# A change to a kernel

A Trainium2 kernel in Tile. Each change is traced through the code before it is run; then its result is given, and at the end why.

## The inputs

From the reference program:

~~~python
D_MODEL = 1024
BATCH = 1
SEQ = 256
DEPTH = 2
GRID_W = 64
CTX_LEN = 256
NORM_EPS = 1e-6
N_BRANCH = 3
D_BRANCH = D_MODEL
D_RNN = D_BRANCH
LRU_BLOCKS = 8
LRU_BLOCK_W = D_RNN // LRU_BLOCKS
LRU_C = 8.0
RNN_CONV = 4
D_HYENA = D_BRANCH
HYENA_ORDER = 2
HYENA_SHORT = 3
HYENA_BANDS = 16
HYENA_EMB = 2 * HYENA_BANDS + 1
HYENA_FFN = 64
HYENA_MIN_DECAY = 3.07
HYENA_MAX_DECAY = 15.35
D_SSM = D_BRANCH
SSM_HEAD_DIM = 64
SSM_HEADS = D_SSM // SSM_HEAD_DIM
SSM_GROUPS = 2
SSM_STATE = 128
SSM_CONV = 4
SSM_CHUNK = 128
D_XBC = D_SSM + 2 * SSM_GROUPS * SSM_STATE
D_FF = -(-8 * D_MODEL // (3 * 256)) * 256
IN_SIZES = (D_RNN, D_RNN, (HYENA_ORDER + 1) * D_HYENA, D_SSM, D_XBC + 2 * SSM_HEADS, N_BRANCH * D_MODEL)
D_IN = sum(IN_SIZES)
kernel_name = 'hybrid_rglru_hyena_ssd_prefix_block'
~~~

The reference program's inputs, by name, type and shape:

~~~text
x: float32 [1, 256, 1024]
c: float32 [1, 1024]
ctx: float32 [1, 256, 1024]
c_ctx: float32 [1024]
w_mod: float32 [2, 1024, 6144]
b_mod: float32 [2, 6144]
norm_mix: float32 [2, 1024]
norm_ffn: float32 [2, 1024]
w_in: float32 [2, 1024, 10784]
rnn_conv_w: float32 [2, 4, 1024]
rnn_conv_b: float32 [2, 1024]
rnn_gate_a_w: float32 [2, 2, 8, 128, 128]
rnn_gate_a_b: float32 [2, 2, 1024]
rnn_gate_x_w: float32 [2, 2, 8, 128, 128]
rnn_gate_x_b: float32 [2, 2, 1024]
rnn_lambda: float32 [2, 2, 1024]
hy_short_w: float32 [2, 3, 3072]
hy_short_b: float32 [2, 3072]
hy_w1: float32 [2, 33, 64]
hy_b1: float32 [2, 64]
hy_w2: float32 [2, 64, 64]
hy_b2: float32 [2, 64]
hy_w3: float32 [2, 64, 4096]
hy_freq: float32 [2, 64]
hy_decay: float32 [2, 4096]
hy_bias: float32 [2, 2, 1024]
ssm_conv_w: float32 [2, 4, 1536]
ssm_conv_b: float32 [2, 1536]
ssm_a_log: float32 [2, 2, 16]
ssm_dt_bias: float32 [2, 2, 16]
ssm_d: float32 [2, 16]
ssm_norm: float32 [2, 1024]
w_branch: float32 [2, 3, 1024, 1024]
w_out: float32 [2, 1024, 1024]
w_up: float32 [2, 1024, 5632]
w_down: float32 [2, 2816, 1024]
final_norm: float32 [1024]
~~~

## The kernel

This version passes the check below. Parts that the changes do not touch are left out, as marked.

~~~python
import math
from contextlib import ExitStack
import numpy as np
import concourse.bass as bass
import concourse.tile as tile
from concourse import mybir
F32 = mybir.dt.float32
F32R = mybir.dt.float32r
AF = mybir.ActivationFunctionType
ALU = mybir.AluOpType
PSUM = bass.MemoryType.PSUM
DRAM = bass.MemoryType.DRAM
UNIT_LAGS = ((2, 2, 2), (4, 4, 6))
R_LAG = 40
LATE = 3
FILT_LAG = (1, 2)
MODSTEP = 3
PREP_LAG = 8
NB = ((0, 0, 5), (1, 2, 2), (2, 2, 2))
HX = {2: (0,), 4: (1,), 6: (2,)}
P = 128
DEPTH = 2
NEG = -1.0e30
DEBUG = False
SPLIT_LAG = 4
D = 1024
KT = D // P
NTOK = 256
T = 2 * NTOK
GW = 64
GR = NTOK // GW
EPS = 1e-6
NFF = 22
FF_PARTS = ((0, 8), (8, 8), (16, 6))
LRU_C = 8.0
MT_RX, MT_RG, MT_Z, MT_P1, MT_P2, MT_SZ, MT_X, MT_B, MT_C, MT_GT, MT_DT = 0, 8, 16, 24, 32, 40, 48, 56, 58, 60, 84
NMT = 85
COLS = (
# ... lines 39 to 44 left out
COL_OFF = {}
# ... lines 46 to 49 left out
NCOL = _o
TABLES = {AF.Exp: "exp", AF.Tanh: "exp", AF.Sigmoid: "sigmoid", AF.Sqrt: "sqrt", AF.Gelu_apprx_tanh: "gelu",
          AF.Silu: "silu", AF.Sin: "sin"}
class Flow:
    def __init__(self, blk):
        self.b = blk
        self.tiles = []
        self.pos = self.ndma = self.nsplit = 0
        self.gens = []
        self.res = {}
        self.raw = {}
        self.split = {}
        self.held = set()
    def add(self, key, src, spans, n, kt=KT, need=None):
        self.tiles.append((key, src, spans, n, kt, need))
    def spawn(self, gen):
        self.gens.append([gen, 0])
        return gen
    def mark(self, key, val=True):
        self.res[key] = val
# ... lines 70 to 94 left out
    def gens_step(self):
        for g in list(self.gens):
            w = g[1]
            if isinstance(w, int):
                if w > 1:
                    g[1] = w - 1
                    continue
            elif w not in self.res:
                continue
            while True:
                if not isinstance(w, int):
                    val = self.res[w]
                else:
                    val = None
                if w in self.held:
                    self.held.discard(w)
                try:
                    w = g[0].send(val)
                except StopIteration:
                    self.gens.remove(g)
                    break
                w = 1 if w is None else w
                g[1] = w
                if isinstance(w, int) or w not in self.res:
                    break
    def busy(self, gens):
        live = [g[0] for g in self.gens]
        return any(g in live for g in gens)
    def drain(self, gens):
        n = 0
        if DEBUG:
            print("drain", self.b.l, self.pos, [(g[0].__name__, g[1]) for g in self.gens])
        while self.busy(gens):
            self.gens_step()
            n += 1
            assert n < 1000, [g[1] for g in self.gens]
        if DEBUG:
            print('   steps', n)
# ... lines 133 to 167 left out
    def run(self, key):
        while True:
            k = self.tiles[self.pos][0]
            self.tile()
            if k == key:
                return
class Block:
    def __init__(self, tc, a, out, es):
        self.tc = tc
        self.nc = tc.nc
        self.a = a
        self.out = out
        self.es = es
        self.f = Flow(self)
        self.ring = (3, 2)
        self.l = 0
        self.table, self.before, self.group = None, [], []
    def pool(self, name, bufs=1, space=None, es=None):
        es = es or self.es
        if space is None:
            return es.enter_context(self.tc.tile_pool(name=name, bufs=bufs))
        return es.enter_context(self.tc.tile_pool(name=name, bufs=bufs, space=space))
    @staticmethod
    def t(pool, shape, tag, dt=F32, bufs=None):
        return pool.tile(list(shape), dt, tag=tag, name=tag, bufs=bufs)
    def mm(self, out, lhsT, rhs, start=True, stop=True):
        self.nc.tensor.matmul(out=out, lhsT=lhsT, rhs=rhs, start=start, stop=stop)
    def tr(self, out, in_):
        n = in_.shape[0]
        self.nc.tensor.transpose(out, in_, self.ident[0:n, 0:n])
    def act(self, out, in_, func=AF.Identity, bias=None, scale=None):
        kw = {}
        if bias is not None:
            kw["bias"] = bias
        if scale is not None:
            kw["scale"] = scale
        ins = self.nc.scalar.activation(out=out, in_=in_, func=func, **kw).ins
        table = TABLES.get(func)
        if table is None:
            return
        if table != self.table:
            self.table, self.before, self.group = table, self.group, []
        for name in self.group[:1] or self.before:
            self.tc.add_manual_dep(ins, name,
                                   mybir.DependencyInfo(mybir.DependencyClass.NoSync, mybir.DependencyReason.DATA),
                                   reason="activation table order")
        self.group.append(ins.name)
    def tt(self, out, in0, in1, op, eng=None):
        (eng or self.nc.vector).tensor_tensor(out=out, in0=in0, in1=in1, op=op)
    def stt(self, out, in0, scalar, in1, op0, op1):
        self.nc.vector.scalar_tensor_tensor(out=out, in0=in0, scalar=scalar, in1=in1, op0=op0, op1=op1)
    def ts(self, out, in0, s1, op0, s2=None, op1=None):
        if op1 is None:
            self.nc.vector.tensor_scalar(out=out, in0=in0, scalar1=s1, scalar2=None, op0=op0)
        else:
            self.nc.vector.tensor_scalar(out=out, in0=in0, scalar1=s1, scalar2=s2, op0=op0, op1=op1)
    def col(self, name, i=0, n=1, rows=P):
        o, w = COL_OFF[name]
        return self.pp[:rows, o + i:o + i + n]
    def pc(self):
        return self.t(self.ps_c, [P, T], "c")
    def setup(self):
        nc, a, t = self.nc, self.a, self.t
        self.cp = self.pool("cp")
        self.base = self.pool("base")
        self.ps_mm = self.pool("ps_mm", 3, PSUM)
        self.ps_a = self.pool("ps_a", 2, PSUM)
        self.ps_b = self.pool("ps_b", 1, PSUM)
        self.ps_c = self.pool("ps_c", 2, PSUM)
        self.dram = self.pool("dram", 1, DRAM)
        cp = self.cp
# ... lines 239 to 241 left out
        nc.sync.dma_start(out=ident, in_=a["ident"])
        ones = t(cp, [P, P], "ones")
        nc.vector.memset(ones, 1.0)
        epsc = t(cp, [P, 1], "epsc")
        nc.vector.memset(epsc, EPS)
        self.ident, self.ones, self.epsc = ident, ones, epsc
        silc = t(cp, [P, KT, 32], "silc")
        nc.vector.memset(silc, 0.0)
        self.act(silc[:, :, 0:2].rearrange("p k s -> p s k"), cs.rearrange("p (s k) -> p s k", s=2), AF.Silu)
        self.silc = silc
        misc = t(cp, [P, 4], "misc")
        nc.gpsimd.dma_start(out=misc, in_=a["misc"])
        self.tneg = misc[:, 0:2]
        self.maska = misc[:, 2:3]
        identr = t(cp, [P, P], "identr", F32R)
# ... lines 257 to 259 left out
        for l in range(DEPTH):
            pp = t(cp, [P, NCOL], f"pp{l}")
            nc.gpsimd.dma_start(out=pp, in_=a["cols"][l])
            modt = t(cp, [P, 6, KT, 2], f"modt{l}")
            self.pps.append(pp)
            self.modts.append(modt)
    def add_in(self, mt, key, lo=0, perm=False):
        spans = [(lo, T)]
# ... lines 268 to 270 left out
        for s, e in spans:
            cm = perm and s >= NTOK
            def pick(name, s=s, e=e, cm=cm):
                def f(k):
                    v = getattr(self, name)[:, k, s:e]
                    return v.rearrange("p (r w) -> p w r", r=GR) if cm else v
                return f
            view = (lambda o: o.rearrange("p (w r) -> p w r", r=GR)) if cm else (lambda o: o)
            out.append((s - lo, e - lo, view, pick("hhi"), pick("hlo")))
        self.f.add(key, self.a["w_in"][self.l, mt], out, T - lo)
    def add_plain(self, key, src, n, rhi, rlo, kt=KT, need=None, cut=False):
        spans = [(0, n, lambda o: o, rhi, rlo)]
        if cut and n > NTOK:
            spans = [(s, s + NTOK, lambda o: o, lambda k, s=s: rhi(k)[:, s:s + NTOK], lambda k, s=s: rlo(k)[:, s:s + NTOK])
                     for s in range(0, n, NTOK)]
        self.f.add(key, src, spans, n, kt, need)
    def mods(self, l, qs):
        todo = [(q, k) for q in qs for k in range(KT)]
        sts = []
        def load(i):
            if i < len(todo):
                st = self.t(self.wm, [P, KT * P], "wm", bufs=self.nwm)
                self.wmq.dma_start(out=st, in_=self.a["w_mod"][l, todo[i][0], todo[i][1]])
                sts.append(st)
        ahead = self.nwm - 1
        for i in range(ahead):
            load(i)
        yield 2 * self.modstep
        for i, (q, k) in enumerate(todo):
            load(i + ahead)
            if k == 0:
                ps = self.t(self.ps_b, [P, T], "b")
            for j in range(4):
                self.mm(ps[32 * j:32 * j + 32, 0:256], self.silc[:, k], sts[i][:, 256 * j:256 * j + 256],
                        start=(k == 0), stop=(k == KT - 1))
            yield self.modstep
            if k == KT - 1:
                row = self.t(self.base, [P, 256], "btmp", bufs=3)
                self.act(row, ps[:, 0:256])
                yield self.modstep
                pt = self.t(self.ps_b, [P, T], "b")
                for h in range(2):
                    self.tr(pt[:, h * P:h * P + P], row[:, h * P:h * P + P])
                o, _ = COL_OFF["b_mod"]
                bm = self.pps[l][:, o + q * KT:o + q * KT + KT]
                for h in range(2):
                    src = pt[:, h * P:h * P + P].rearrange("p (j s) -> p j s", j=4)[:, :, 0:2]
                    dst = self.modts[l][:, q].rearrange("p (j h) s -> p h j s", h=2)[:, h]
                    b = bm.rearrange("p (j h) -> p h j", h=2)[:, h].unsqueeze(2).to_broadcast([P, 4, 2])
                    self.tt(dst, src, b, ALU.add)
    def rms_r(self, sq_sum, n, f=1.0, keep=True):
        nb = n // P
        ps = self.pc()
        for b in range(nb):
            self.mm(ps[:, b:b + 1], sq_sum[:, b * P:b * P + P], self.ones[:, 0:1])
        rc = self.t(self.base, [P, 4], "rc")
        self.act(rc[:, 0:nb], ps[:, 0:nb], AF.Sqrt, bias=self.epsc, scale=f / D)
        self.nc.vector.reciprocal(out=rc[:, 0:nb], in_=rc[:, 0:nb])
        ps = self.pc()
        for b in range(nb):
            self.mm(ps[:, b * P:b * P + P], rc[:, b:b + 1].to_broadcast([P, P]), self.ident)
        if not keep:
            return ps
# ... lines 334 to 336 left out
    def sqrt_table(self):
        self.act(self.t(self.base, [P, 1], "dummy"), self.epsc, AF.Sqrt)
    def sq_acc(self, acc, k, xs, s0=0):
        for s, x in enumerate(xs, s0):
            sl = slice(s * NTOK, s * NTOK + NTOK)
            if k == 0:
                self.act(acc[:, sl], x, AF.Square)
            else:
                sq = self.t(self.base, [P, T], "btmp", bufs=3)
                self.act(sq[:, sl], x, AF.Square)
                self.tt(acc[:, sl], acc[:, sl], sq[:, sl], ALU.add)
    def g_sumsq(self, x, acc):
        yield 6
        for k in range(KT):
            self.sq_acc(acc, k, [x[0][:, k], x[1][:, k]])
            yield 1
    def g_norm(self, l, xs, mi, acc, qsh, wname, out, wait=None):
# ... lines 354 to 358 left out
        am = self.t(self.base, [P, KT, 2], "am")
        w = self.pps[l][:, o:o + KT].unsqueeze(2).to_broadcast([P, KT, 2])
        self.stt(am, mod[:, qsh + 1], 1.0, w, ALU.add, ALU.mult)
        if not wait:
# ... lines 363 to 379 left out
    def softplus_cols(self, sc, x, out):
        ab, e, s, s2, p = sc
        self.act(ab, x, AF.Abs)
        self.act(e, ab, AF.Exp, scale=-1.0)
        self.ts(s, e, 2.0, ALU.add)
        self.nc.vector.reciprocal(out=s, in_=s)
# ... lines 386 to 393 left out
    def silu2(self, out, x):
        n = x.shape[-1]
        th = self.t(self.ssd_pool, [P, T], "th")
        self.act(th[:, 0:n], x, AF.Tanh, scale=0.5)
        self.stt(out, th[:, 0:n], 1.0, x, ALU.add, ALU.mult)
    def conv(self, u, ps, w0, wstep, wname, bcol, taps):
        c = lambda k: self.col(wname, w0 + k * wstep)
        self.act(u, ps, AF.Identity, bias=bcol, scale=c(taps[0][0]))
        uv = u.rearrange("p (s n) -> p s n", n=NTOK)
        pv = ps.rearrange("p (s n) -> p s n", n=NTOK)
        for k, sh in taps[1:]:
            if sh < 0:
                o, i = uv[:, :, -sh:], pv[:, :, 0:NTOK + sh]
            else:
                o, i = uv[:, :, 0:NTOK - sh], pv[:, :, sh:]
            self.stt(o, i, c(k), o, ALU.mult, ALU.add)
    TAPS4 = ((2, 0), (1, -1), (0, -2), (3, 1))
    TAPS3 = ((1, 0), (0, -1), (2, 1))
    def ssd_start(self, last):
# ... lines 413 to 416 left out
        reset = self.rt("u0", 64)
        nc.gpsimd.dma_start(out=reset, in_=a["reset"])
        self.reset = reset
        mst = self.rt("u1", cols=2 * P + 32)
        nc.gpsimd.dma_start(out=mst, in_=a["masksel"])
        self.maskr = t(pl, [P, 2, P], "maskr", F32R)
        self.sel = t(pl, [P, 32], "sel", F32R)
        self.mst = mst
        av = t(pl, [P, 64], "av")
        nc.gpsimd.dma_start(out=av, in_=a["a_log"][self.l].partition_broadcast(P))
        self.av = av
        dsk = t(pl, [P, 16], "dsk")
        nc.gpsimd.dma_start(out=dsk, in_=a["ssm_d"][self.l].partition_broadcast(P))
        self.dsk = dsk
        self.btok = t(pl, [P, 2, 4, P], "btok")
# ... lines 432 to 435 left out
        if not last:
            y.append(t(self.base, [P, KT, NTOK], "yl"))
        self.ys = y
    def g_prep(self):
        nc = self.nc
        yield PREP_LAG
        self.act(self.av, self.av, AF.Exp)
        self.f.mark(("avok", self.l))
        yield PREP_LAG
# ... lines 445 to 452 left out
    def rt(self, tag, rows=P, cols=T):
        return self.t(self.rg_pool, [P, T], tag)[0:rows, 0:cols]
    def g_dt(self):
# ... lines 456 to 470 left out
        dta = h[6].rearrange("p (c h) -> p c h", c=4)
        self.stt(dta, dtt, -1.0, self.av.unsqueeze(1).to_broadcast([P, 4, 64]), ALU.mult, ALU.mult)
        yield 4
        pt2 = self.pc()
        for c in range(4):
            self.tr(pt2[0:64, c * P:c * P + P], dta[:, c])
        acum = self.rt("w1", 64)
        nc.vector.tensor_tensor_scan(out=acum[0:32], data0=self.reset[0:32], data1=pt2[0:32], initial=0.0,
                                     op0=ALU.mult, op1=ALU.add)
# ... lines 480 to 490 left out
        pe = self.pc()
        self.mm(pe[:, 0:256], self.ones[0:64, :], dg.rearrange("p c h -> p (c h)"))
        pa = self.pc()
        for c in range(4):
            self.tr(pa[:, c * 64:c * 64 + 64], acum[:, c * P:c * P + P])
        dec = t(pl, [P, 4, 64], "dec")
        self.act(dec.rearrange("p c h -> p (c h)"), pe[:, 0:256], AF.Exp)
        aend = h[9].rearrange("p (c h) -> p c h", c=4)
        self.act(aend.rearrange("p c h -> p (c h)"), pe[:, 0:256])
        pav = pa[:, 0:256].rearrange("p (c h) -> p c h", c=4)
        ea = t(pl, [P, 4, 64], "ea")
        self.act(ea, pav, AF.Exp)
        nega = t(pl, [P, 4, 64], "nega")
        self.act(nega, pav, AF.Identity, scale=-1.0)
        yield 1
        wst = t(pl, [P, 4, 64], "wstt")
        self.tt(wst, aend, nega, ALU.add)
        self.act(wst, wst, AF.Exp)
        self.tt(wst, wst, dtt, ALU.mult)
        self.dtt, self.stk, self.dec, self.ea, self.nega, self.wst = dtt, stk, dec, ea, nega, wst
        self.f.mark(("dtok", self.l))
    def g_bc(self, g):
# ... lines 513 to 525 left out
        self.silu2(cc, cc)
        self.act(self.btok[:, g].rearrange("p c n -> p (c n)"), pt, scale=0.25)
        yield 3
        pt = self.pc()
        for c in self.yc:
            o = c * P - y0
            self.mm(pt[:, o:o + P], b[:, c * P:c * P + P], cc[:, o:o + P])
        self.act(self.cb[:, g], pt[:, 0:ny], scale=0.25)
        self.ct[g] = cc
        self.f.mark(("bcok", self.l, g))
    def g_x(self, j):
# ... lines 537 to 548 left out
        for c in range(4):
            self.tr(pt[:, c * P:c * P + P], xc[:, c * P:c * P + P])
        self.act(self.xt[g][:, :, jj * P:jj * P + P], pt.rearrange("p (c n) -> p c n", c=4), scale=0.5)
        self.f.mark(("xok", self.l, j))
    def g_z(self, j):
        if j > 1:
            yield ("gdone", self.l, j - 2)
        ps = yield ("Z", j)
        zs = self.t(self.ssd_pool, [P, self.ny], "zs", bufs=2)
        self.silu2(zs, ps[:, 0:self.ny])
        self.f.mark(("zok", self.l, j), zs)
    def g_states(self, g):
# ... lines 561 to 568 left out
        hd = lambda v: v.rearrange("p (h e) -> p h e", h=8)
        sc = lambda v, c, d: v[:, c, d * 32 + g * 8:d * 32 + g * 8 + 8].unsqueeze(2).to_broadcast([P, 8, 64])
        yi = t(pl, [P, len(yc), 512], "yi")
        self.yi[g] = yi
        order = ((0, 1, 2, 3), (1, 0, 3, 2))
        xw = {}
        def weigh(n):
            for d in range(2):
                c = order[d][n]
                x = t(pl, [P, 512], "xw", bufs=2)
                self.tt(hd(x), hd(xt[:, c]), sc(self.wst, c, d), ALU.mult, eng=nc.gpsimd)
                xw[d] = x
        weigh(0)
        dk = self.dsk[:, 8 * g:8 * g + 8].unsqueeze(2).to_broadcast([P, 8, 64])
        for c in yc:
            self.tt(hd(yi[:, c - yc[0]]), hd(xt[:, c]), dk, ALU.mult, eng=nc.gpsimd)
        yield 2
        h = [None, None]
        for n in range(4):
            for d in range(2):
                c = order[d][n]
                if n and c in yc:
                    pin = self.pc()
                    self.mm(pin, self.ct[g][:, c * P - y0:c * P - y0 + P], h[d])
                    tmp = t(pl, [P, 512], "yt")
                    self.tt(hd(tmp), hd(pin), sc(self.ea, c, d), ALU.mult)
# ... lines 595 to 597 left out
                pst = self.pc()
                self.mm(pst, self.btok[:, g, c], xw[d])
                if n == 0:
                    h[d] = t(pl, [P, 512], f"h{d}")
# ... lines 602 to 610 left out
    def g_heads(self, g):
# ... lines 612 to 617 left out
        em, py, xd = {}, {}, {}
        def weigh(jj, d):
            x = t(pl, [P, nyc, P], "xd", bufs=3)
            h = d * 32 + 8 * g + 2 * jj
            self.tt(x.rearrange("p c (h e) -> p c h e", h=2),
                    xt[:, yc[0]:, jj * P:jj * P + P].rearrange("p c (h e) -> p c h e", h=2),
                    self.dtt[:, yc[0]:, h:h + 2].unsqueeze(3).to_broadcast([P, nyc, 2, 64]), ALU.mult,
                    eng=self.nc.gpsimd)
            xd[jj, d] = x
        weigh(0, 0)
        for i in range(len(units) + 2):
            if i >= 2:
                jj, e, d = units[i - 2]
                if e == 0 and d == 0:
                    p = t(self.ps_b, [P, T], "b")
                    py[jj] = p
                    for c in range(nyc):
                        self.mm(p[:, c * P:c * P + P], yi[:, c, jj * P:jj * P + P], self.ident, start=(c == 0), stop=False)
                m = em.pop(i - 2)
                for c in range(nyc):
                    self.mm(py[jj][e * 64:e * 64 + 64, c * P:c * P + P], xd[jj, d][:, c, e * 64:e * 64 + 64],
                            m[:, c * P:c * P + P], start=False, stop=(d == 1 and c == nyc - 1))
                if e == 1 and d == 1:
                    zs = yield ("zok", self.l, 4 * g + jj)
                    self.gate(4 * g + jj, py[jj], zs)
                    self.f.mark(("gdone", self.l, 4 * g + jj))
            if i < len(units):
                jj, e, d = units[i]
                if e == 0 and d == 0:
                    weigh(jj, 1)
                if e == 0 and d == 1 and jj < 3:
                    weigh(jj + 1, 0)
                h = 2 * (4 * g + jj) + e
                hx = d * 32 + h
                pr = t(self.ps_a, [P, T], "a")
                ix = d * 16 + h
                self.mm(pr[:, 0:ny], self.sel[:, ix:ix + 1].to_broadcast([P, P]), self.stk[:, y0:T],
                        start=True, stop=False)
                self.mm(pr[:, 0:ny].rearrange("p (c n) -> p c n", n=P), self.identr,
                        self.maskr[:, d].unsqueeze(1).to_broadcast([P, nyc, P]), start=False, stop=True)
                m = t(pl, [P, ny], "em", bufs=3)
                em[i] = m
                for c in yc:
                    o = c * P - y0
                    self.act(m[:, o:o + P], pr[:, o:o + P], AF.Exp, bias=self.nega[:, c, hx:hx + 1])
            if 1 <= i <= len(units):
                m = em[i - 1]
# ... lines 665 to 667 left out
    def gate(self, j, yt, zs):
        ys = []
        for s0 in range(0, self.ny, NTOK):
# ... lines 671 to 675 left out
            else:
                self.tt(y, tin, zin, ALU.mult)
            ys.append(y)
        self.sq_acc(self.yacc, j, ys)
        if j == KT - 1:
# ... lines 681 to 694 left out
    def g_lru(self, last, yout):
        nc, t, pl, l = self.nc, self.t, self.rg_pool, self.l
        gp = nc.gpsimd
        y0 = NTOK if last else 0
        n = T - y0
        for pr in range(KT // 2):
            js = (2 * pr, 2 * pr + 1)
            gws, us = [], []
            for e, j in enumerate(js):
                gw = t(pl, [P, 4, P], f"gw{e}")
                gp.dma_start(out=gw, in_=self.a["gate_w"][l, j])
                gws.append(gw)
            for e, j in enumerate(js):
                ps = yield ("rx", j)
                u = self.rt(f"u{e}")
                self.conv(u, ps, j, KT, "rnn_conv_w", self.col("rnn_conv_b", j), self.TAPS4)
                us.append(u)
            yield 2
            rr, ii, aa = [], [], []
            for e, j in enumerate(js):
                r = t(pl, [P, 2, T], f"r{e}")
                i = t(pl, [P, 2, T], f"i{e}")
                for d in range(2):
                    for g, out, name in ((0, r, "rnn_gate_a_b"), (2, i, "rnn_gate_x_b")):
                        ps = self.pc()
                        self.mm(ps, gws[e][:, g + d], us[e])
                        self.act(out[:, d], ps, AF.Sigmoid, bias=self.col(name, d * KT + j))
                rr.append(r)
                ii.append(i)
            yield 1
            for e in range(2):
                self.tt(ii[e], ii[e], us[e].unsqueeze(1).to_broadcast([P, 2, T]), ALU.mult, eng=gp)
            for e, j in enumerate(js):
                av = [self.rt(f"w{e}"), None]
                for d in (1, 0):
# ... lines 730 to 732 left out
                    a = av[1 - d]
                    self.act(a, rr[e][:, d], AF.Exp, scale=self.c8[:, q:q + 1])
                    self.act(rr[e][:, d], rr[e][:, d], AF.Tanh, scale=self.ch[:, q:q + 1])
                    yield 1
                aa.append((av[1], av[0]))
            pgs = []
            for j in js:
                ps = yield ("rg", j)
                pgs.append(ps)
            gls = []
            for e in range(2):
                gl = t(pl, [P, n], "gl", bufs=2)
                self.act(gl, pgs[e][:, 0:n], AF.Gelu_apprx_tanh)
                gls.append(gl)
            for e in range(2):
                self.act(rr[e], rr[e], AF.Sqrt)
# ... lines 749 to 754 left out
                yield 1
                h, av = r[:, 0], aa[e][0]
                nc.vector.tensor_tensor_scan(out=h, data0=av, data1=i[:, 0], initial=0.0, op0=ALU.mult, op1=ALU.add)
                h, av = r[:, 1], aa[e][1]
                for s in range(2):
                    sl = slice(s * NTOK, s * NTOK + NTOK)
                    ini = 0.0 if s == 0 else h[:, 0:1]
                    nc.vector.tensor_tensor_scan(out=h[:, sl][:, ::-1], data0=av[:, sl][:, ::-1],
                                                 data1=i[:, 1, sl][:, ::-1], initial=ini, op0=ALU.mult, op1=ALU.add)
                self.tt(r[:, 0, y0:T], r[:, 0, y0:T], r[:, 1, y0:T], ALU.add, eng=gp)
                yield 1
                self.tt(gls[e], gls[e], r[:, 0, y0:T], ALU.mult)
                gp.dma_start(out=yout[j][:, 0:n], in_=gls[e])
    def g_hy_start(self):
        nc, a, t, pl = self.nc, self.a, self.t, self.hy_pool
        inv = t(pl, [P, 4, P], "inv")
        nc.gpsimd.dma_start(out=inv, in_=a["inv"])
        fst = t(pl, [P, 4, P], "t1")
        nc.gpsimd.dma_start(out=fst, in_=a["fwd"])
        fhi = t(pl, [P, 4, P], "fhi", F32R)
        flo = t(pl, [P, 4, P], "flo", F32R)
        self.inv, self.fhi, self.flo = inv, fhi, flo
        self.ks = {}
        for i in range(4):
            self.load_ks(i // 2, i % 2)
        yield 5
        self.act(fhi, fst)
        self.tt(flo, fst, fhi.bitcast(F32), ALU.subtract)
        self.f.mark(("fok", self.l))
    def sin_rr(self, x, q, outs):
        big = 12582912.0
        self.ts(q, x, 1.0 / (2.0 * math.pi), ALU.mult)
        self.ts(q, q, big, ALU.add)
        self.ts(q, q, big, ALU.subtract)
        for c in (6.28125, 1.93500518798828125e-3, 3.0199159819567529e-7):
            self.stt(x, q, -c, x, ALU.mult, ALU.add)
        lim = 3.1415925
        self.ts(x, x, lim, ALU.min, -lim, ALU.max)
        for o in outs:
            self.act(o, x, AF.Sin)
    def g_filters(self, l, fp, sets):
        nc, a, t = self.nc, self.a, self.t
        col = lambda name: self.pps[l][:64, COL_OFF[name][0]:COL_OFF[name][0] + 1]
        emb = t(fp, [33, NTOK], "emb")
        self.wmq.dma_start(out=emb, in_=a["emb"])
        w1 = t(fp, [33, 64], "w1")
        self.wmq.dma_start(out=w1, in_=a["hy_w1"][l])
        w2 = t(fp, [64, 64], "w2")
        self.wmq.dma_start(out=w2, in_=a["hy_w2"][l])
        kbas = t(fp, [P, 5, P], "kbas")
        nc.gpsimd.dma_start(out=kbas, in_=a["kbas"])
        h2 = t(fp, [P, 2, NTOK], "h2")
        fr = col("hy_freq")
        x, q, h1 = (sets[0][0][i][0:64, 0:NTOK] for i in range(3))
        ps = self.pc()
        self.mm(ps[0:64, 0:NTOK], w1, emb)
        self.ts(x, ps[0:64, 0:NTOK], col("hy_b1"), ALU.add, fr, ALU.mult)
        yield 2 * FILT_LAG[l]
        self.sin_rr(x, q, [h1])
        yield 2 * FILT_LAG[l]
        ps = self.pc()
        self.mm(ps[0:64, 0:NTOK], w2, h1)
        self.ts(x, ps[0:64, 0:NTOK], col("hy_b2"), ALU.add, fr, ALU.mult)
        nc.vector.memset(h2, 0.0)
        yield 2 * FILT_LAG[l]
        self.sin_rr(x, q, [h2[0:64, 0], h2[64:128, 1]])
        yield 2 * FILT_LAG[l]
        def work(i):
            for jp in range(i, KT // 2, len(sets)):
                if i:
                    yield 1
                yield from self.filt(l, jp, fp, kbas, h2, *sets[i])
        self.fgens = [self.f.spawn(work(i)) for i in range(len(sets))]
    def slots(self):
        w = [self.t(self.base, [P, KT, T], tag) for tag in ("hhi", "hlo")]
        return [w[i // KT][:, i % KT] for i in range(11)], w[1][:, 3:KT], self.ps_c, "c"
    def filt(self, l, jp, fp, kbas, h2, sl, ks, pool, ptag):
        nc, t = self.nc, self.t
        fs = FILT_LAG[l]
        gp = nc.gpsimd
        pc = lambda: t(pool, [P, T], ptag)
        hv = {(ti, d): sl[2 * ti + d] for ti in range(2) for d in range(2)}
        acc, s0, dcs = sl[4], sl[5], sl[6:8]
        dcy, w3 = sl[8:10], sl[10]
        q = gp
        q.dma_start(out=w3, in_=self.a["hy_w3"][l, jp])
        for d in range(2):
            src = self.a["hy_decay"][l, jp, d * 512:d * 512 + 512]
            if l:
                q.dma_start(out=dcy[d], in_=src.partition_broadcast(P))
            else:
                q.dma_start(out=dcy[d][0:1], in_=src.unsqueeze(0))
        yield 2 * fs
        for n, (d, ti) in enumerate(((0, 0), (0, 1), (1, 0), (1, 1))):
            dc = dcs[n % 2]
            if l == 0 and ti == 0:
                pd = pc()
                self.mm(pd, self.ones[0:1], dcy[d][0:1])
                self.act(dcy[d], pd)
            self.act(dc, dcy[d], AF.Exp, scale=self.tneg[:, ti:ti + 1])
            ps = pc()
            self.mm(ps, h2[:, d, ti * P:ti * P + P], w3)
            h = hv[ti, d]
            if ti == 0:
                self.stt(h, ps, self.maska, dc, ALU.mult, ALU.mult)
            else:
                self.tt(h, ps, dc, ALU.mult)
            yield fs
            if n == 0:
                self.act(acc, h, AF.Abs)
            else:
                self.act(dc, h, AF.Abs)
                self.tt(acc, acc, dc, ALU.add)
        a0, a1, b0, b1 = hv[0, 0], hv[0, 1], hv[1, 0], hv[1, 1]
        s1, d0, d1 = dcs[0], dcs[1], b0
        self.tt(s0, a0, a1, ALU.add)
        self.tt(d0, a0, a1, ALU.subtract, eng=gp)
        self.tt(s1, b0, b1, ALU.add)
        self.tt(d1, b0, b1, ALU.subtract, eng=gp)
        yield fs
        pt = pc()
        for b in range(4):
            self.mm(pt[:, b:b + 1], acc[:, b * P:b * P + P], self.ones[:, 0:1])
            self.mm(pt[:, 4 + b:5 + b], w3[:, b * P:b * P + P], h2[:, 0, 0:1])
        kc = self.kcol[l][:, jp]
        inv, cb, k0 = kc[:, 0:4], kc[:, 4:8], kc[:, 8:12]
        self.act(k0, pt[:, 4:8])
        self.act(inv, pt[:, 4:8], AF.Abs)
        self.tt(inv, inv, pt[:, 0:4], ALU.add)
        nc.vector.reciprocal(out=inv, in_=inv)
        self.tt(cb, inv, k0, ALU.mult)
        o, _ = COL_OFF["hy_bias"]
        hb = self.pps[l][:, o:o + 2 * KT].rearrange("p (o j) -> p o j", o=2)[:, :, 2 * jp:2 * jp + 2]
        self.tt(cb.rearrange("p (o j) -> p o j", o=2), cb.rearrange("p (o j) -> p o j", o=2), hb, ALU.add)
        sp, sm, dm, dp = a0, s0, a1, b0
        self.tt(sp, s0, s1, ALU.add)
        self.tt(sm, s0, s1, ALU.subtract)
        self.tt(dm, d0, d1, ALU.subtract, eng=gp)
        self.tt(dp, d0, d1, ALU.add, eng=gp)
        yield 2 * fs
        for n, src in enumerate((sp, sm, sp, dm, dp)):
            ps = pc()
            self.mm(ps, kbas[:, n], src)
            self.act(ks[:, n], ps)
            yield fs
        q.dma_start(out=self.kd[l, jp], in_=ks)
    def load_ks(self, jp, o):
        k = self.t(self.hy_pool, [P, 5, 256], f"ks{o}", bufs=2)
        self.nc.gpsimd.dma_start(out=k, in_=self.kd[self.l, jp][:, :, o * 256:o * 256 + 256])
        self.ks[jp, o] = k
    def g_part(self, u, n, js, w):
        t, pl = self.t, self.hp_pool
# ... lines 907 to 917 left out
    def spawn_parts(self, u, js, w):
        for n in range(3):
            self.f.spawn(self.g_part(u, n, js, w))
    def g_unit(self, u, js, un, jp, yout, last):
        nc, t, pl = self.nc, self.t, self.hy_pool
        yl = UNIT_LAGS[last]
        rev = slice(NTOK - 1, P - 1, -1)
        w = NTOK if last else T
        if u or not last:
            self.spawn_parts(u, js, w)
        nb = 2 if last else 1
# ... lines 929 to 932 left out
        for o in range(2):
# ... lines 934 to 945 left out
            yield ("fok", self.l)
            fc = t(self.ps_a, [P, 2, 256], "a")
            fs = t(self.ps_a, [P, 2, 256], "a")
            for f, grp, b, src in ((fc, 0, 0, 0), (fc, 1, 1, 1), (fs, 0, 2, 1), (fs, 1, 3, 0)):
                self.mm(f[:, grp], self.fhi[:, b], th[:, src], start=True, stop=False)
                self.mm(f[:, grp], self.fhi[:, b], tl[:, src], start=False, stop=False)
                self.mm(f[:, grp], self.flo[:, b], th[:, src], start=False, stop=True)
            ks = self.ks[jp, o]
            def kv(sl):
                if last:
                    return ks[:, sl]
                return ks[:, sl, un * P:un * P + P].unsqueeze(2).to_broadcast([P, 2, 2, P])
            def fv(f):
                return f if last else f.rearrange("p g (s c) -> p g s c", s=2)
# ... lines 960 to 971 left out
            self.tt(qq, qq, t2, ALU.subtract)
            if (last or un == 1) and jp + 2 < KT // 2:
                self.load_ks(jp + 2, o)
            p = yield ("part", self.l, u, o + 1)
            yield yl[2]
            uv = t(self.ps_b, [P, 2, 2, P], "b")
            for s in range(2):
                c = slice(s * P, s * P + P)
                self.mm(uv[:, 0, s], pp[:, 0, c], self.inv[:, 0], start=True, stop=False)
                self.mm(uv[:, 0, s], qq[:, 1, c], self.inv[:, 3], start=False, stop=True)
                self.mm(uv[:, 1, s], pp[:, 1, c], self.inv[:, 1], start=True, stop=False)
                self.mm(uv[:, 1, s], qq[:, 0, c], self.inv[:, 2], start=False, stop=True)
            inv, cb = self.kcol[self.l][:, jp, 0:4], self.kcol[self.l][:, jp, 4:8]
            vs = pp[:, 0].rearrange("p (s n) -> p s n", s=2)
            g = t(pl, [P, 2, NTOK], "t1")
            for sp, ti in spans:
                iv, cv = inv[:, o * 2 + ti:o * 2 + ti + 1], cb[:, o * 2 + ti:o * 2 + ti + 1]
                self.act(vs[:, sp], uv[:, 1, sp], AF.Identity, scale=iv)
                self.stt(g[:, sp, 0:P], z[:, sp, 0:P], cv, vs[:, sp], ALU.mult, ALU.add)
                self.stt(g[:, sp, rev], z[:, sp, rev], cv, vs[:, sp], ALU.mult, ALU.subtract)
                self.stt(g[:, sp, 0:P], uv[:, 0, sp], iv, g[:, sp, 0:P], ALU.mult, ALU.add)
                self.stt(g[:, sp, rev], uv[:, 0, sp], iv, g[:, sp, rev], ALU.mult, ALU.add)
            if last and o:
                self.tt(yout[:, js[0]:js[0] + 2], p, g, ALU.mult)
            else:
# ... lines 997 to 1001 left out
        if not last:
            nc.gpsimd.dma_start(out=yout[js[0]], in_=z.rearrange("p s n -> p (s n)"))
    def g_split(self, b, yd, n):
        t = self.t
        def tiles():
            bufs = 1 if n > NTOK else 2
            self.sb[b] = tuple(t(self.sp_pool, [P, KT, n], tag, F32R, bufs=bufs) for tag in ("shi", "slo"))
            return self.sb[b]
        if b == 2:
# ... lines 1011 to 1024 left out
            if n > NTOK:
                self.m.append(t(self.base, [P, KT, NTOK], "yl"))
        else:
            ys = []
            def load(j):
                if b and n <= NTOK:
                    ys.append(yd[:, j])
                    return
                y = t(self.sp_pool, [P, n], "yld", bufs=3 if n > NTOK else 2)
                self.nc.gpsimd.dma_start(out=y, in_=yd[j][:, 0:n])
                ys.append(y)
            if b:
                yield ("split", self.l, 0)
# ... lines 1038 to 1040 left out
            yield ("splitgo", self.l, b)
            yield R_LAG if n <= NTOK and not b else 1
            shi, slo = tiles()
            for j in range(KT):
# ... lines 1045 to 1051 left out
    def g_branch(self, b, n):
        t = self.t
        gs = {}
        def gates():
            for j in range(KT):
                ps = yield ("gt", b, j)
                gs[j] = t(self.base, [P, T], "btmp", bufs=3)[:, 0:n]
                self.act(gs[j], ps[:, 0:n], AF.Tanh, scale=0.5)
        self.gate_gen = self.f.spawn(gates())
        for j in range(KT):
# ... lines 1062 to 1074 left out
    def split_m(self, j):
        a = self.t(self.v_pool, [P, T], "vh", F32R, bufs=11)
        b = self.t(self.v_pool, [P, T], "vl", F32R, bufs=11)
        for s, m in enumerate(self.m):
            sl = slice(s * NTOK, s * NTOK + NTOK)
            self.act(a[:, sl], m[:, j], scale=0.5)
            self.stt(b[:, sl], m[:, j], 0.5, a[:, sl].bitcast(F32), ALU.mult, ALU.subtract)
        self.mh.append(a)
        self.ml.append(b)
    @staticmethod
    def by_stream(key, ns):
        if ns == 1:
            return [(key + (j,), j, (0,)) for j in range(KT)]
        j0 = KT - LATE
        return [(key + (j,), j, range(ns)) for j in range(j0)] + [(key + (j, s), j, (s,)) for s in range(ns) for j in range(j0, KT)]
    def residual(self, ps, xin, x, q, mi, j, ss, acc):
        for s in ss:
            o = s * NTOK if len(ss) > 1 else 0
            self.stt(x[s][:, j], ps[:, o:o + NTOK], self.modt[:, q, j, mi[s]:mi[s] + 1], xin[s], ALU.mult, ALU.add)
        if acc is not None:
            self.sq_acc(acc, j, [x[s][:, j] for s in ss], ss[0])
            if j == KT - 1:
                for s in ss:
                    self.f.mark((("sum", self.l, q), s))
    def g_out(self, xprev, xnew, mi, acc):
        xp = {}
        for key, j, ss in self.by_stream(("wo",), len(xnew)):
            if j not in xp:
                xp[j] = xprev(j)
            if j == 4 and ss[0] == 0:
                self.sqrt_table()
            ps = yield key
            self.residual(ps, xp[j], xnew, 2, mi, j, ss, acc)
# ... lines 1108 to 1120 left out
    def g_down(self, x, mi, acc):
        for i in range(len(FF_PARTS)):
            end = i == len(FF_PARTS) - 1
            for key, j, ss in self.by_stream(("dn", i), len(x) if end else 1):
                if not end:
                    ss = range(len(x))
                if end and j == 2:
                    self.sqrt_table()
                ps = yield key
                self.residual(ps, [xx[:, j] for xx in x], x, 5, mi, j, ss, acc if end else None)
    def plan(self, last):
# ... lines 1132 to 1134 left out
        X = lambda j: self.add_in(MT_X + j, ("X", j), perm=True)
        Z = lambda j: self.add_in(MT_SZ + j, ("Z", j), lo=y0)
        H = lambda i, j: self.add_in(MT_Z + 8 * i + j, ("hy", i, j), lo=y0)
        RX = lambda j: self.add_in(MT_RX + j, ("rx", j))
        RG = lambda j: self.add_in(MT_RG + j, ("rg", j), lo=y0)
        GT = lambda b, j: self.add_in(MT_GT + b * KT + j, ("gt", b, j), lo=y0)
        WB = lambda b, j: self.add_plain(("wb", b, j), a["w_branch"][l, b, j], n, lambda k: self.sb[b][0][:, k],
# ... lines 1142 to 1158 left out
        def s_branch(j):
            WB(2, j)
            if j + 2 < KT:
                GT(2, j + 2)
        def sr_branch():
            for j in range(KT):
                s_branch(j)
                yield
            GT(0, 0)
            for j in range(KT):
                if j + 1 < KT:
                    GT(0, j + 1)
                WB(0, j)
                yield
# ... lines 1173 to 1186 left out
        for b in (1,) if last else (0, 1):
            GT(b, 0)
            for j in range(KT):
                if j + 1 < KT:
                    GT(b, j + 1)
                WB(b, j)
        def add_streams(key, src, hi, lo, kt, ns):
            for ky, j, ss in self.by_stream(key, ns):
                w = n if ns == 1 else len(ss) * NTOK
                o = ss[0] * NTOK
                self.add_plain(ky, src(j), w, lambda k, o=o, w=w: hi(k)[:, o:o + w], lambda k, o=o, w=w: lo(k)[:, o:o + w], kt)
        add_streams(("wo",), lambda j: a["w_out"][l, j], lambda k: self.mh[k], lambda k: self.ml[k], KT, n // NTOK)
        def up(i):
            for w, s in ((0, "ug"), (1, "uu")):
                self.add_plain((s, i), a["w_up"][l, w, i], n, lambda k: self.fhi2[:, k, 0:n], lambda k: self.flo2[:, k, 0:n], cut=i == 0)
        nup = 0
        for i, (k0, nk) in enumerate(FF_PARTS):
            while nup < min(k0 + nk + 1, NFF):
                up(nup)
                nup += 1
            add_streams(("dn", i), lambda j, k0=k0, nk=nk: a["w_down"][l, j][:, k0:k0 + nk],
                        lambda k, k0=k0: self.vh[k0 + k], lambda k, k0=k0: self.vl[k0 + k], nk,
                        n // NTOK if i == len(FF_PARTS) - 1 else 1)
    def h_tiles(self):
        self.hhi, self.hlo = (self.t(self.base, [P, KT, T], tag, F32R) for tag in ("hhi", "hlo"))
        return self.hhi, self.hlo
    def run(self):
        nc, t, f = self.nc, self.t, self.f
        self.setup()
        x = [t(self.base, [P, KT, NTOK], "yc"), t(self.base, [P, KT, NTOK], "yl")]
        yr = [t(self.dram, [P, T], f"yr{j}") for j in range(KT)]
        yh = [t(self.dram, [P, T], f"yh{j}") for j in range(KT)]
        self.kd = {(l, jp): t(self.dram, [P, 5, T], f"kd{l}{jp}") for l in range(DEPTH) for jp in range(KT // 2)}
        self.kcol = [t(self.cp, [P, KT // 2, 12], f"kcol{l}") for l in range(DEPTH)]
        acc = t(self.base, [P, T], "nacc")
        self.wp = self.pool("wp")
        for l in range(DEPTH):
            self.l = l
            last = l == DEPTH - 1
            self.pp, self.modt = self.pps[l], self.modts[l]
            f.res.clear()
            self.plan(last)
            y0 = NTOK if last else 0
            n = T - y0
            mi = (1,) if last else (0, 1)
            with ExitStack() as ls:
                self.ring = (4, 3) if last else (4, 2)
                if last:
                    self.wx = self.pool("wx", es=ls)
                st = ExitStack()
                if l == 0:
                    self.wm = self.pool("wm0", es=st)
                    self.nwm, self.wmq, self.modstep = 9, nc.sync, 1
                    fp = self.pool("fl0", es=st)
                    sets = []
                    for i in range(2):
                        w = t(fp, [P, 2 * KT, T], f"w{i}")
                        sets.append(([w[:, k] for k in range(11)], w[:, 11:]) + ((self.ps_a, "a"), (self.ps_c, "c"))[i])
                    f.spawn(self.g_filters(0, fp, sets))
                    f.gens_step()
                    g = f.spawn(self.mods(0, (1, 0)))
                    f.gens_step()
                    for s in range(2):
                        nc.sync.dma_start(out=x[s], in_=self.a["x"][s])
                    sq = f.spawn(self.g_sumsq(x, acc))
                    f.drain([g, sq])
                f.prefetch()
                if l == 0:
                    f.spawn(self.g_norm(0, x, (0, 1), acc, 0, "norm_mix", self.h_tiles))
                f.drain([g[0] for g in f.gens])
                f.drain(self.fgens)
                st.close()
                self.sb, self.mh, self.ml, self.vh, self.vl = {}, [], [], {}, {}
                if last:
                    self.hp_pool = self.pool("hp", es=ls)
                with self.tc.tile_pool(name=f"ssd{l}", bufs=1) as self.ssd_pool, \
                        self.tc.tile_pool(name=f"rg{l}", bufs=1) as self.rg_pool:
                    self.ssd_start(last)
                    f.spawn(self.g_prep())
                    f.spawn(self.g_dt())
                    for g in range(2):
                        f.spawn(self.g_bc(g))
                    for j in range(KT):
                        f.spawn(self.g_x(j))
                    for j in range(KT):
                        f.spawn(self.g_z(j))
                    for g in range(2):
                        f.spawn(self.g_states(g))
                        f.spawn(self.g_heads(g))
                    f.spawn(self.g_lru(last, yr))
                    br = f.spawn(self.g_branch(2, n))
                    if last:
                        self.spawn_parts(0, (0, 1), n)
                    f.tile(2)
                    f.run(("gt", 2, 1))
                    f.drain([g[0] for g in f.gens if g[0] not in (br, self.gate_gen)])
                self.sp_pool = self.pool(f"sp{l}", es=ls)
                if last:
                    yh = t(self.sp_pool, [P, KT, NTOK], "yh")
                with self.tc.tile_pool(name=f"hy{l}", bufs=1) as self.hy_pool:
                    if not last:
                        self.hp_pool = self.hy_pool
                    f.spawn(self.g_split(2, None, n))
# ... lines 1290 to 1302 left out
                self.wm = self.v_pool
                self.nwm, self.wmq, self.modstep = 3, nc.gpsimd, 2
                md = None
                if not last:
# ... lines 1307 to 1312 left out
                for b in (1,) if last else (0, 1):
                    f.spawn(self.g_branch(b, n))
                    f.run(("wb", b, 7))
                    if not last and b == 0:
                        f.mark(("splitgo", l, 1))
                f.drain([g[0] for g in f.gens if g[0] is not md])
                def xprev(j):
                    if last:
                        return [x[1][:, j]]
                    b = t(self.sp_pool, [P, n], "yld", bufs=3)
                    for s in range(2):
                        nc.gpsimd.dma_start(out=b[:, s * NTOK:s * NTOK + NTOK], in_=self.a["x"][s, :, j])
                    return [b[:, 0:NTOK], b[:, NTOK:T]]
                if last:
# ... lines 1327 to 1332 left out
                def h2_tiles():
                    self.fhi2, self.flo2 = (t(self.sp_pool, [P, KT, n], tag, F32R, bufs=bufs) for tag in ("shi", "slo"))
                    return self.fhi2, self.flo2
# ... lines 1336 to 1345 left out
                if not last:
                    f.tile(2)
# ... lines 1348 to 1358 left out
def build(tc, a, out):
    with ExitStack() as es:
        Block(tc, a, out, es).run()
def _consts():
# ... lines 1363 to 1381 left out
    kq[0, 0] = 1.0
    kbas = np.stack([kce, kco, kq, kse, kso], 1)
    f4 = np.float32
    n = NTOK
# ... lines 1386 to 1401 left out
    for h in range(16):
        for d in range(2):
            masksel[32 * d + h, 2 * P + 16 * d + h] = 1.0
            masksel[64 + 32 * d + h, 2 * P + 16 * d + h] = 1.0
    reset = np.ones((64, T), f4)
    reset[0:32, ::P] = 0.0
    reset[32:64, P - 1::P] = 0.0
    return {"ident": np.eye(P, dtype=f4), "fwd": fwd.astype(f4), "inv": inv.astype(f4), "kbas": kbas.astype(f4),
            "emb": np.ascontiguousarray(emb[tok].T), "misc": misc, "masksel": masksel, "reset": reset}
def layout(inp):
    g = {k: np.asarray(v) for k, v in inp.items()}
    def chan(v):
        v = v.reshape(-1, v.shape[-1] // P, P)
        return v.reshape(-1, P).T
    def tiles(w):
        k, m = w.shape
        return np.ascontiguousarray(w.reshape(k // P, P, m // P, P).transpose(2, 1, 0, 3))
    def row_col(v):
        c = np.zeros((P, 1), np.float32)
        c[:v.shape[0], 0] = v
        return c
# ... lines 1423 to 1438 left out
    a["hy_w2"] = g["hy_w2"]
    a["hy_w3"] = np.ascontiguousarray(
        g["hy_w3"].reshape(DEPTH, 64, 2, 2, 4, 256).transpose(0, 4, 2, 1, 3, 5).reshape(DEPTH, 4, P, 512))
    a["hy_decay"] = np.ascontiguousarray(
        g["hy_decay"].reshape(DEPTH, 2, 2, 4, 256).transpose(0, 3, 1, 2, 4).reshape(DEPTH, 4, 1024))
    al = np.zeros((DEPTH, 64), np.float32)
    al[:, 0:16] = g["ssm_a_log"][:, 0]
# ... lines 1446 to 1452 left out
    for l in range(DEPTH):
        c = []
        for name, w in COLS:
            if name in ("hy_b1", "hy_b2", "hy_freq"):
                v = row_col(g[name][l])
            elif name == "dt_bias":
                v = row_col(db[l])
            else:
                v = chan(g[name][l])
            assert v.shape == (P, w), (name, v.shape)
            c.append(v)
        cols.append(np.concatenate(c, 1))
    a["cols"] = np.ascontiguousarray(np.stack(cols))
    a["final_norm"] = np.ascontiguousarray(chan(g["final_norm"]))
    return {k: np.ascontiguousarray(v) for k, v in a.items()}
def kernel(**inputs):
    import concourse.bacc as _bacc
    from concourse.bass_utils import run_bass_kernel_spmd as _run
    arrays = layout(inputs)
    nc = _bacc.Bacc("TRN2", target_bir_lowering=False, num_devices=1)
    a = {k: nc.dram_tensor(f"in_{k}", v.shape, F32, kind="ExternalInput").ap() for k, v in arrays.items()}
    out = nc.dram_tensor("out", (KT, P, NTOK), F32, kind="ExternalOutput").ap()
    with tile.TileContext(nc) as tc:
        build(tc, a, out)
    r = _run(nc, [{f"in_{k}": v for k, v in arrays.items()}], core_ids=[0])
    o = r.results[0]["out"]
    return np.ascontiguousarray(o.reshape(D, NTOK).T).reshape(1, NTOK, D)
~~~

## The check

Each version is built for the chip and then run in the instruction-level simulator with its race detector on. The run must end, and the outputs must be finite and agree with the reference within bounds. A version can fail by a data race, a semaphore race, a deadlock, NaN or inf, wrong values, a read of memory that it has not written, or a refusal by the build. The simulator fills memory that was never written with NaN and refuses most reads of bytes that still belong to an earlier tile. Tile gives a tile its slot at its first write; tiles of one tag take their slots in the order in which the code first writes them, while other ready work may be reordered; a deadlock over slots is found when the kernel is built.

## Change 1, to the kernel above

~~~diff
--- before.py
+++ after.py
@@ -797,12 +797,19 @@
         col = lambda name: self.pps[l][:64, COL_OFF[name][0]:COL_OFF[name][0] + 1]
         emb = t(fp, [33, NTOK], "emb")
         self.wmq.dma_start(out=emb, in_=a["emb"])
+        if l == 0:
+            for jp in range(KT // 2):
+                r = 32 * (jp // 2)
+                self.wmq.dma_start(out=sets[jp % 2][0][11][r:r + 1], in_=a["hy_decay"][l, jp].unsqueeze(0))
         w1 = t(fp, [33, 64], "w1")
         self.wmq.dma_start(out=w1, in_=a["hy_w1"][l])
         w2 = t(fp, [64, 64], "w2")
         self.wmq.dma_start(out=w2, in_=a["hy_w2"][l])
         kbas = t(fp, [P, 5, P], "kbas")
-        nc.gpsimd.dma_start(out=kbas, in_=a["kbas"])
+        self.wmq.dma_start(out=kbas, in_=a["kbas"])
+        if l == 0:
+            for i in range(2):
+                self.wmq.dma_start(out=sets[i][0][10], in_=a["hy_w3"][l, i])
         h2 = t(fp, [P, 2, NTOK], "h2")
         fr = col("hy_freq")
         x, q, h1 = (sets[0][0][i][0:64, 0:NTOK] for i in range(3))
@@ -837,21 +844,22 @@
         acc, s0, dcs = sl[4], sl[5], sl[6:8]
         dcy, w3 = sl[8:10], sl[10]
         q = gp
-        q.dma_start(out=w3, in_=self.a["hy_w3"][l, jp])
+        if l or jp > 1:
+            q.dma_start(out=w3, in_=self.a["hy_w3"][l, jp])
         for d in range(2):
-            src = self.a["hy_decay"][l, jp, d * 512:d * 512 + 512]
             if l:
-                q.dma_start(out=dcy[d], in_=src.partition_broadcast(P))
-            else:
-                q.dma_start(out=dcy[d][0:1], in_=src.unsqueeze(0))
+                q.dma_start(out=dcy[d], in_=self.a["hy_decay"][l, jp, d * 512:d * 512 + 512].partition_broadcast(P))
         yield 2 * fs
         for n, (d, ti) in enumerate(((0, 0), (0, 1), (1, 0), (1, 1))):
             dc = dcs[n % 2]
-            if l == 0 and ti == 0:
+            if l:
+                self.act(dc, dcy[d], AF.Exp, scale=self.tneg[:, ti:ti + 1])
+            elif ti == 0:
                 pd = pc()
-                self.mm(pd, self.ones[0:1], dcy[d][0:1])
-                self.act(dcy[d], pd)
-            self.act(dc, dcy[d], AF.Exp, scale=self.tneg[:, ti:ti + 1])
+                r = 32 * (jp // 2)
+                self.mm(pd, self.ones[r:r + 1], dcy[d][r:r + 1])
+                for i in range(2):
+                    self.act(dcs[i], pd, AF.Exp, scale=self.tneg[:, i:i + 1])
             ps = pc()
             self.mm(ps, h2[:, d, ti * P:ti * P + P], w3)
             h = hv[ti, d]
@@ -1241,7 +1249,7 @@
                     sets = []
                     for i in range(2):
                         w = t(fp, [P, 2 * KT, T], f"w{i}")
-                        sets.append(([w[:, k] for k in range(11)], w[:, 11:]) + ((self.ps_a, "a"), (self.ps_c, "c"))[i])
+                        sets.append(([w[:, k] for k in range(11)] + [w[:, 8:10]], w[:, 11:]) + ((self.ps_a, "a"), (self.ps_c, "c"))[i])
                     f.spawn(self.g_filters(0, fp, sets))
                     f.gens_step()
                     g = f.spawn(self.mods(0, (1, 0)))
~~~

### Trace

1. The hunks, in order.
 - `g_filters`, layer 0 only: four new `self.wmq.dma_start` calls put `hy_decay[l, jp]` into row `r = 32 * (jp // 2)` of `sets[jp % 2][0][11]`.
 - `kbas` moves from `nc.gpsimd` to `self.wmq`.
 - Layer 0 loads `hy_w3[l, 0]` and `hy_w3[l, 1]` into `sets[i][0][10]` up front.
 - `filt`: the load of `w3` is kept for `l or jp > 1`. The layer 0 decay loads go, and the layer 1 loads stay.
 - `filt` loop: layer 1 keeps its Exp. Layer 0 multiplies row `r` of ones by row `r` of `dcy[d]` at `ti == 0`, then writes Exp into both `dcs[0]` and `dcs[1]` from `pd`. The copy `self.act(dcy[d], pd)` goes.
 - `run`: each layer 0 set gains a twelfth entry, `w[:, 8:10]`. No tile, tag or bank is added.

2. Names and index bounds. `sets[i][0]` had 11 entries, `w[:, 0]` to `w[:, 10]`; entry 11 is now `w[:, 8:10]`, shape [128, 2, 512]. `filt` reads `dcy, w3 = sl[8:10], sl[10]`, so `dcy[0]` is `w[:, 8]` and `dcy[1]` is `w[:, 9]`: the same bytes as entry 11. `slots()` returns 11 entries, but every use of entry 11 stands under `if l == 0`. In layer 0 `len(sets)` is 2, so `range(2)` fits. `self.wmq` is set to `nc.sync` before `f.spawn(self.g_filters(0, fp, sets))`. Names and bounds hold.

3. Who reads which row? `work(i)` runs `range(i, 4, 2)`: set 0 takes jp 0 and 2, set 1 takes jp 1 and 3. The loads give jp 0: set 0, row 0; jp 1: set 1, row 0; jp 2: set 0, row 32; jp 3: set 1, row 32. `filt` recomputes `r = 32 * (jp // 2)`: 0, 0, 32, 32. They match. The source is 1024 long, and the destination row is 2 × 512, contiguous in `w`. Element 0 to 511 lands in `dcy[0]` and 512 to 1023 in `dcy[1]`, the halves that the removed `d * 512:d * 512 + 512` picked.

4. Do the forms agree for the DMA? `a["hy_decay"][l, jp].unsqueeze(0)` is [1, 1024], and `sets[..][11][r:r + 1]` is [1, 2, 512]. Both name 1024 elements in the same order, and a DMA moves contiguous runs. Whether the builder insists on equal dimension lists is not shown by any printed line, and the Trainium skill does not say. The kernel elsewhere writes `z.rearrange("p s n -> p (s n)")` for a DMA, which makes shapes equal, but that is no evidence of a rule. This stays an open risk of a build refusal, not a finding.

5. Is row 32 still intact when jp 2 starts? During jp 0 the writers of set 0 are: `hv` (entries 0 to 3), `acc` 4, `s0` 5, `dcs` 6 and 7, `w3` 10, `ks` 11 to 15 of `w`, and x, q, h1 on entries 0 to 2 earlier. `sp, sm, dm, dp` and `d1` reuse entries 0, 5, 1 and 2. Nothing writes 8 or 9, because `self.act(dcy[d], pd)`, which filled all 128 rows, is deleted. Had it stayed, row 32 would have been lost. Its removal closes the question.

6. Is anything unwritten read in entries 8 and 9? Only `dcy[d][r:r + 1]` is read in layer 0, at row 0 or 32, each written by a DMA. The rest of those entries is left unwritten and unread. In layer 1 all 128 rows are filled by `partition_broadcast(P)` before the Exp. No NaN can come from here.

7. The matmul at row 32. `self.ones[32:33]` is [1, 128] and `dcy[d][32:33]` is [1, 512]; both start at partition 32. The Trainium skill's TensorE page lets operands start at 0, 32, 64 or 96, with the row tile following from that start. `ones` is [P, P] and memset whole, so row 32 holds 1.0. The output is [128, 512] fp32 = 2048 bytes, one bank, from partition 0, with start and stop both true. The product is 1.0 × decay with K = 1, the same value on every partition.

8. The loop by hand, jp 0. n = 0, (d, ti) = (0, 0): `dcs[0]` = exp(tneg0 · decay), `dcs[1]` = exp(tneg1 · decay); `h` uses `dc = dcs[0]`; then `self.act(acc, h, AF.Abs)` touches no `dcs`. n = 1, (0, 1): `dc = dcs[1]`, still the tneg1 value, is used for `h`, and only afterwards overwritten by Abs and added to `acc`. n = 2, (1, 0): both are rewritten from a new `pd` for d = 1; `dcs[0]` is used and then overwritten by Abs. n = 3, (1, 1): `dcs[1]` is used, untouched since n = 2. After the loop `s1, d0` reuse them. Old pairing was `dcs[n % 2]` with `ti = n % 2`: the same. Values agree.

9. Could the early Exp into `dcs[1]` at n = 2 overrun the `acc` add of n = 1, or that of jp 2 overrun the readers of `d0`? Both are later in program order on tracked tile ranges, so Tile puts a wait on the reader. The manual table edges in `act` go only from a later instruction to earlier names, so no cycle arises.

10. PSUM slots. `pd` is followed by its two Exps and then by `ps = pc()`, in the same order and number as before in a pool of 2. `pd` is released by two ScalarE reads that need `dcs` free; those wait on older work, none of it needing a later PSUM tile of that tag.

11. `w3` timing. For jp 0 and 1 `sets[i][0][10]` holds `hy_w3[0, i]`, and `work(i)` first takes jp = i. For jp 2 and 3 the gpsimd DMA rewrites entry 10 after the last read, `w3[:, b * P:b * P + P]` of the previous trip, tracked by Tile. `kbas` is the same tile and source on another queue; in layer 1 `wmq` comes from unprinted or later lines (`self.nwm, self.wmq, self.modstep = 3, nc.gpsimd, 2`), already used by `emb`. Loads of rows 0 and 32 touch disjoint partitions. The lines of `prefetch` and `g_norm` are left out and do not name these tiles in what is printed.

12. Weighing. The riskiest new access is the row 32 read two trips after its load; step 5 closes it by the deleted copy. The `dcs[1]` value held across a trip closes in step 8. What remains is the builder's view of [1, 2, 512] against [1, 1024], with equal counts and order, on which the printed lines show no refusal. The forecast is a pass, with a build refusal as the main alternative.

Verdict before the run: it passes the check (chance of passing: 75 in 100).

### Result

The version deadlocked.

~~~text
DeadlockException: Deadlock detected!
Tile sp_nl_11366 (needed by I-11368, InstTensorScalarPtr from kernel.py::221) is waiting for a slot of tag 'sp_nl' (without tag= or offset=, a tile's tag is its name) of pool 'cp' (bufs=1); all of that tag's slots are held by sp_nl_1180.
Tile w1_142 (needed by I-143, InstDMACopy from kernel.py::805) is waiting for a slot of tag 'w1' (without tag= or offset=, a tile's tag is its name) of pool 'fl0' (bufs=1); all of that tag's slots are held by w1_135.
Tile whi0_825 (needed by I-827, InstActivation from kernel.py::204) is waiting for a slot of tag 'whi0' (without tag= or offset=, a tile's tag is its name) of pool 'wp' (bufs=1); all of that tag's slots are held by whi0_462.
Tile whi1_831 (needed by I-833, InstActivation from kernel.py::204) is waiting for a slot of tag 'whi1' (without tag= or offset=, a tile's tag is its name) of pool 'wp' (bufs=1); all of that tag's slots are held by whi1_468.
Tile wst_829 (needed by I-830, InstDMACopy from kernel.py::78) is waiting for a slot of tag 'wst' (without tag= or offset=, a tile's tag is its name) of pool 'wp' (bufs=4); all of that tag's slots are held by wst_458, wst_460, wst_466, wst_472.
If the tiles on a line above must be live at the same time, raise bufs= for their tag or give some of them another tag.
  line 1483, in kernel: with tile.TileContext(nc) as tc:
~~~

## Trying a fix

The second line of the message is the root: `w1_142`, the `hy_w1` tile written by DMA I-143 at line 805, waits in `fl0` for the one slot that `w1_135` holds. In `run`, `f"w{i}"` with i = 1 names the second filter set `w1`, the same tag. Before the change `hy_w1` was written first, read by the first matmul and released before `filt` wrote the set. The new decay loads write `sets[1][0][11]` ahead of line 805, so the set takes the slot. Its last reads, in `filt`, come after the matmul that needs `w1_142`. The lines for `sp_nl`, `whi0`, `whi1` and `wst` are likely stalls behind this one. Separate tags are one cure. Renaming the sets touches layer 0 only and keeps the early loads; `w2` and the other printed `fl0` tags do not collide.

~~~diff
--- before.py
+++ after.py
@@ -1249,5 +1249,5 @@
                     sets = []
                     for i in range(2):
-                        w = t(fp, [P, 2 * KT, T], f"w{i}")
+                        w = t(fp, [P, 2 * KT, T], f"fset{i}")
                         sets.append(([w[:, k] for k in range(11)] + [w[:, 8:10]], w[:, 11:]) + ((self.ps_a, "a"), (self.ps_c, "c"))[i])
                     f.spawn(self.g_filters(0, fp, sets))
~~~

With tags `fset0` and `fset1` each set owns its slot, and `hy_w1` has `w1` alone, so the early decay loads block nothing. The pool grows by the [33, 64] tile, 256 bytes per partition before padding, beside two sets of 32 KiB; an overflow is possible but unlikely. The decay loads were traced without a shape refusal. A later fault hidden by the deadlock, such as in the row 32 matmul, is the remaining risk, and a pass is likely. Chance of passing: 88 in 100.

The patched version passed the check.

The run confirms that separate tags for the second set and the `hy_w1` tile end the deadlock, and that the [1, 2, 512] loads build; the patched version was not run on a chip. It cures the fault and gives up no part of the change, only the shared slot's space. Giving the `hy_w1` tile another tag in `g_filters` would also do. That the other four lines are stalls behind this one was guessed at left-out lines.

## Why change 1 failed

By the stated Tile rule, a tile takes its slot at its first write, so under a shared tag with `bufs=1` the tile written first must not need the one left waiting. Before the change, `g_filters` spawned `work(i)` only after the code of both filter matmuls. That order let the weight use the slot and give it back before set 1 was first written.

On a chip. The build stops while the instructions are being ordered, so no program exists and nothing reaches a chip.

The trace in hindsight. No step compared the SBUF tags in pool `fl0`. Step 1 says "No tile, tag or bank is added", which is true, but the change moves a tile's first write, and that is what assigns a slot. Step 2 closed names and index bounds only. Step 10 looked at slots, but only for PSUM.

The printed code held both tags: `f"w{i}"` over `range(2)` yields `w1`, and `t(fp, [33, 64], "w1")` stands on the line right after the new loop.

Step 9's "no cycle arises" covered only the activation-table edges, and no step looked for a cycle over SBUF slots. Step 4's open question about the DMA shapes is settled by the patched version, which keeps those loads. Step 12's "What remains is the builder's view of [1, 2, 512] against [1, 1024]" was false: the slot of tag `w1` was still open.

To carry over. When a change moves a tile's first write earlier, list every tile of the same pool whose tag string, formatted tags expanded, is equal, and check that the tile now taking the slot does not depend on the one left waiting.
